# A change to a kernel

A Trainium2 kernel in raw Bass. Each change is traced through the code before it is run; then its result is given, and at the end why.

## The inputs

From the reference program:

~~~python
D_MODEL = 1024
BATCH = 1
SEQ = 1024
DEPTH = 2
GRID_W = 64
CTX_LEN = 256
Q_BLOCK = 128
ROPE_BASE = 10000.0
RMS_EPS = 1e-6
LN_EPS = 1e-5
MLA_HEADS = 8
MLA_Q_LORA = 384
MLA_KV_LORA = 256
MLA_NOPE = 64
MLA_ROPE = 32
MLA_V = 64
MLA_QK = MLA_NOPE + MLA_ROPE
MLA_SCALE = MLA_QK ** -0.5
HEAD_DIM = 64
GQA_HEADS = 8
GQA_KV_HEADS = 2
GQA_GROUP = GQA_HEADS // GQA_KV_HEADS
GQA_SCALE = HEAD_DIM ** -0.5
MIX_WIDTH = MLA_HEADS * MLA_V + GQA_HEADS * HEAD_DIM
IN_SPLITS = (MLA_Q_LORA,
             MLA_Q_LORA + MLA_KV_LORA,
             MLA_Q_LORA + MLA_KV_LORA + MLA_ROPE,
             MLA_Q_LORA + MLA_KV_LORA + MLA_ROPE + GQA_HEADS * HEAD_DIM,
             MLA_Q_LORA + MLA_KV_LORA + MLA_ROPE + (GQA_HEADS + GQA_KV_HEADS) * HEAD_DIM)
IN_COLS = MLA_Q_LORA + MLA_KV_LORA + MLA_ROPE + (GQA_HEADS + 2 * GQA_KV_HEADS) * HEAD_DIM
N_GROUPS = 4
EXPERTS_PER_GROUP = 8
N_EXPERTS = N_GROUPS * EXPERTS_PER_GROUP
TOP_K = 2
D_FF_EXPERT = 512
MOE_BLOCK = 128
def setup_inputs(seed: int = 0) -> dict:
    key = jax.random.key(seed)
    ks = jax.random.split(key, 26)
    f32 = jnp.float32
    L, D = DEPTH, D_MODEL
    def nrm(k, shape, scale):
        return jax.random.normal(k, shape, f32) * scale
    return {
        "x": nrm(ks[0], (BATCH, SEQ, D), 1.0),
        "c": nrm(ks[1], (BATCH, D), 1.0),
        "ctx": nrm(ks[2], (BATCH, CTX_LEN, D), 1.0),
        "c_ctx": nrm(ks[3], (D,), 1.0),
        "w_ada": nrm(ks[4], (L, D, 6 * D), D ** -0.5),
        "b_ada": nrm(ks[5], (L, 6 * D), 0.02),
        "w_in": nrm(ks[6], (L, D, IN_COLS), D ** -0.5),
        "g_q_a": 1.0 + nrm(ks[7], (L, MLA_Q_LORA), 0.02),
        "w_q_b": nrm(ks[8], (L, MLA_Q_LORA, MLA_HEADS * MLA_QK), MLA_Q_LORA ** -0.5),
        "g_kv_a": 1.0 + nrm(ks[9], (L, MLA_KV_LORA), 0.02),
        "w_kv_b": nrm(ks[10], (L, MLA_KV_LORA, MLA_HEADS * (MLA_NOPE + MLA_V)), MLA_KV_LORA ** -0.5),
        "g_gqa_q": 1.0 + nrm(ks[11], (L, HEAD_DIM), 0.02),
        "g_gqa_k": 1.0 + nrm(ks[12], (L, HEAD_DIM), 0.02),
        "w_o": nrm(ks[13], (L, MIX_WIDTH, D), MIX_WIDTH ** -0.5 * BETA),
        "ln1_g": 1.0 + nrm(ks[14], (L, D), 0.02),
        "ln1_b": nrm(ks[15], (L, D), 0.02),
        "w_router_grp": nrm(ks[16], (L, D, N_GROUPS), D ** -0.5),
        "b_router_grp": nrm(ks[17], (L, N_GROUPS), 0.01),
        "w_router_exp": nrm(ks[18], (L, D, N_EXPERTS), D ** -0.5),
        "b_router_exp": nrm(ks[19], (L, N_EXPERTS), 0.01),
        "w_gate": nrm(ks[20], (L, N_EXPERTS, D, D_FF_EXPERT), D ** -0.5),
        "w_up": nrm(ks[21], (L, N_EXPERTS, D, D_FF_EXPERT), D ** -0.5),
        "w_down": nrm(ks[22], (L, N_EXPERTS, D_FF_EXPERT, D), D_FF_EXPERT ** -0.5 * BETA),
        "ln2_g": 1.0 + nrm(ks[23], (L, D), 0.02),
        "ln2_b": nrm(ks[24], (L, D), 0.02),
    }
def setup_inputs(seed=0):
    import zlib
    import numpy as np
    out = dict(_drawn_inputs(seed))
    spreads = {}
    factors = {'ctx': 4.284,
     'g_q_a': 8.0,
     'g_kv_a': 8.0,
     'g_gqa_q': 8.0,
     'g_gqa_k': 8.0,
     'b_router_grp': 8.0,
     'b_router_exp': 6.266}
    for name, (base, spread) in spreads.items():
        noise = np.random.default_rng([zlib.crc32(name.encode()), seed]).standard_normal(out[name].shape)
        drawn = base * np.exp(spread * noise) if base else spread * noise
        out[name] = __import__('jax').numpy.asarray(drawn.astype(out[name].dtype))
    for name, factor in factors.items():
        out[name] = (out[name] * factor).astype(out[name].dtype)
    return out
~~~

## The kernel

This version passes the check below. Parts that the changes do not touch are left out, as marked.

~~~python
import numpy as np
import concourse.bass as bass
from concourse import mybir
from contextlib import ExitStack, contextmanager
F32 = mybir.dt.float32
I32 = mybir.dt.int32
F32R = mybir.dt.float32r
ALU = mybir.AluOpType
ACT = mybir.ActivationFunctionType
AX = mybir.AxisListType
P = 128
D = 1024
# ... lines 13 to 15 left out
KC = D // P
CT = CTX // P
LT = SEQ // P
NT = CT + LT
# ... lines 20 to 24 left out
QK = NOPE + ROPE
# ... lines 26 to 34 left out
NGRP, PER, NE, TOPK, FF = 4, 8, 32, 2, 512
ALPHA = (2.0 * DEPTH) ** 0.25
BIG = 1.0e30
def n_blocks(tiles):
    return (tiles * P * TOPK + NE * (P - 1)) // P
AD_N, AD_Q, AD_K, AD_BUF = 1024, 256, 2, 4
AD_STEPS = DEPTH * 6 * D // AD_N
# ... lines 42 to 47 stand in the diff
    def start(self, base):
        self.base, self.n = base, 0
    def step(self, ins):
        ins.then_inc(self.sem, 1)
        self.n += 1
        return self.base + self.n
# ... lines 54 to 61 stand in the diff
            nc.sync.sem_inc(got[-1], start)
        return got[-1]
    yield new
    nc.clear_and_free_semaphores(got)
    nc.all_engine_barrier()
def projections(nc, A, S, C, R, layer):
# ... lines 68 to 70 left out
    with ExitStack() as cx:
        new_semaphore = cx.enter_context(semaphores(nc))
        def sb(name, shape, dt=F32):
            return cx.enter_context(nc.sbuf_tensor(f"{name}{layer}", shape, dt))
        def sem(name, start=1):
            return new_semaphore(f"{name}{layer}", start)
# ... lines 77 to 111 left out
        if first_layer:
# ... lines 113 to 119 left out
            ad_small, ad_bias, ad_clear, row_clear, silu_done = sem("ad_small"), sem("ad_bias", 0), sem("ad_clear"), sem("row_clear"), sem("silu_done")
# ... lines 121 to 138 left out
        w_loaded, x_loaded, z_loaded = sem("w_loaded"), sem("x_loaded"), [sem(f"z_loaded{n}", 0) for n in range(3)]
        prep = sem("prep", 0)
        t_full, freed, hi_done = sem("t_full"), [sem("freed0"), sem("freed1")], sem("hi_done")
# ... lines 142 to 149 left out
        block = cx.enter_context(nc.Block())
# ... lines 151 to 159 left out
        def _(sp):
# ... lines 161 to 223 left out
        def _(pool):
# ... lines 225 to 300 left out
        def _(act):
# ... lines 302 to 309 left out
            def load_x(t):
                if first_layer:
                    src = A["ctx"][0] if isinstance(t, int) and t < CT else A["x"][0]
                    at = t if isinstance(t, int) and t < CT else t - CT
                else:
                    src, at = S["x_s"], t
# ... lines 316 to 782 left out
def attention(nc, S, C, layer):
    G0 = H_MLA // 2
    first_layer = layer < DEPTH - 1
    U = []
# ... lines 787 to 789 left out
        for half in range(2):
            U.append((pair, CT + half * LT // 2, LT // 2, NT))
    LATENT = [u for u in range(len(U)) if U[u][3] == NT]
# ... lines 793 to 809 left out
        for v, half in ((u + 2, 0), (u + 1, 2)):
# ... lines 811 to 820 left out
    early = [0, 1] if first_layer else [0]
    begun = [(v, s) for v in early for s in range(2 * U[v][2])] + [(LATENT[1], s) for s in range(2)]
    T_BEFORE = {(v, s): early.index(v) for v in early for s in range(2 * U[v][2])}
    T_BEFORE.update({(LATENT[1], s): len(early) for s in range(2)})
    turns = list(early)
# ... lines 826 to 846 left out
    with ExitStack() as cx:
        new_semaphore = cx.enter_context(semaphores(nc))
        def sb(n, shape, dt=F32):
            return cx.enter_context(nc.sbuf_tensor(f"at_{n}{layer}", shape, dt))
        def sem(n):
            return new_semaphore(f"at_{n}{layer}", 0)
# ... lines 853 to 859 left out
        raw = sb("raw", [P, 2, 512])
# ... lines 861 to 877 left out
        block = cx.enter_context(nc.Block())
# ... lines 879 to 882 left out
        def load_q(eng, u, x):
            pair, t0, na, kb, nq = place(u)
            s = u % QR
            if pair < G0:
                src = S["q_mla"][t0:t0 + na, x, :, 2 * pair:2 * pair + 2, :]
                dst = q[0:QK, s, x, 0:na]
            else:
                h = 2 * (pair - G0)
                rows = P if x == 0 else HD
                src = S["q_gqa"][t0:t0 + na, 0:rows, h:h + 2, :]
                dst = q[0:rows, s, x, 0:na]
# ... lines 894 to 898 left out
        def _(sp):
# ... lines 900 to 945 left out
        def _(pe):
# ... lines 947 to 1021 left out
                    ins = nc.tensor.matmul(op[VD * h:VD * h + VD, 0:nq], C["ones"][:, 0:VD], acc[:, u % 2, h, 0:nq], start=True, stop=True)
# ... lines 1023 to 1051 left out
        def _(act):
# ... lines 1053 to 1078 left out
            ones = C["ones"][:, 0:1]
# ... lines 1080 to 1097 left out
        def _(dve):
# ... lines 1099 to 1143 left out
        def _(pool):
# ... lines 1145 to 1178 left out
def pool_rstd(nc, pool, C, mv, veps, rstd, mv_ready, eps_done, rstd_ready, t):
    pool.wait_ge(mv_ready, t + 2)
# ... lines 1181 to 1194 stand in the diff
        def sb(n, shape, dt=F32):
# ... lines 1196 to 1202 stand in the diff
        b_r = sb("b_r", [P, NR])
        bc = sb("bc", [P, 2, 3, D])
# ... lines 1205 to 1223 left out
        w_loaded, o_loaded = [sem(f"w_loaded{p}") for p in range(WP)], [sem(f"o_loaded{b}") for b in range(2)]
        wh_done, wl_done, oh_done, ol_done = sem("wh_done"), sem("wl_done"), sem("oh_done"), sem("ol_done")
        gate_loaded, v_loaded = [[sem(f"{n}_loaded{stream}") for stream in range(2)] for n in ("gate", "v")]
        ln_loaded, r_loaded, x_loaded = sem("ln_loaded"), sem("r_loaded"), sem("x_loaded")
# ... lines 1228 to 1232 left out
        block = cx.enter_context(nc.Block())
        def row(ap, t):
            return ap.rearrange("(t p) n -> t p n", p=P)[t + first]
        @block.sync
        def _(sp):
            def load(t):
# ... lines 1239 to 1245 stand in the diff
                sp.dma_start(tile[(slice(None),) * len(tile.shape)], C["dram"][k]).then_inc(T["loaded"], 16)
# ... lines 1247 to 1252 stand in the diff
                c0 = layer * 6 * D + part * D
                pool.dma_start(bc[:, stream, n, :], S["ada"][stream, c0:c0 + D].partition_broadcast(P)).then_inc(done, 16)
            pool.wait_ge(w_loaded[0], 16)
            pool.dma_start(ln[:, 0, :], A["ln1_g"][layer].partition_broadcast(P)).then_inc(ln_loaded, 16)
            pool.dma_start(ln[:, 1, :], A["ln1_b"][layer].partition_broadcast(P)).then_inc(ln_loaded, 16)
            for stream in streams:
                row_of(stream, 4, 2, v_loaded[stream])
                row_of(stream, 3, 1, v_loaded[stream])
                row_of(stream, 2, 0, gate_loaded[stream])
            pool.dma_start(w_r[:, :, 0:NGRP], A["w_router_grp"][layer].rearrange("(p a) n -> p a n", a=KC)).then_inc(r_loaded, 16)
            pool.dma_start(w_r[:, :, NGRP:NR], A["w_router_exp"][layer].rearrange("(p a) n -> p a n", a=KC)).then_inc(r_loaded, 16)
            pool.dma_start(b_r[:, 0:NGRP], A["b_router_grp"][layer].partition_broadcast(P)).then_inc(r_loaded, 16)
            pool.dma_start(b_r[:, NGRP:NR], A["b_router_exp"][layer].partition_broadcast(P)).then_inc(r_loaded, 16)
            for t in range(n_tiles):
                pool.wait_ge(mv_ready, t + 1)
                nc.gpsimd.tensor_tensor(veps[:, :], mv[:, 1:2], C["eps"][:, 15:16], ALU.add).then_inc(eps_done, 1)
                pool.wait_ge(eps_done, t + 1)
                nc.gpsimd.tensor_tensor(rstd[:, :], veps[:, :], C["mhalf"][:, 0:1], ALU.pow).then_inc(rstd_done, 1)
        @block.scalar
        def _(act):
            def take_o(t):
# ... lines 1274 to 1276 left out
                nc.scalar.activation(oh[:, t % 2], ot[:, t % 2], ACT.Copy).then_inc(oh_done, 1)
            def take_h(t):
                act.wait_ge(t_full, 2 * t + 1)
                if t > 0:
                    act.wait_ge(r_full, t)
                nc.scalar.activation(hT[:, 0:4, :], tp[0][:, :, :], ACT.Copy).then_inc(t_taken, 1)
                act.wait_ge(t_full, 2 * t + 2)
                nc.scalar.activation(hT[:, 4:8, :], tp[1][:, :, :], ACT.Copy).then_inc(t_taken, 1)
            def load_x(t):
                if layer == 0:
                    src = A["ctx"][0].rearrange("(t p) n -> t p n", p=P)[t] if t < n_ctx else A["x"][0].rearrange("(t p) n -> t p n", p=P)[t - n_ctx]
                else:
                    src = row(S["x_s"], t)
                act.dma_start(xt[:, :], src).then_inc(x_loaded, 16)
# ... lines 1291 to 1297 stand in the diff
            for t in range(n_tiles):
                if t > 0:
                    take_h(t - 1)
# ... lines 1301 to 1306 left out
                act.dma_start(row(S["h_s"], t), h[:, :]).then_inc(h_stored, 16)
                act.wait_ge(x1_ready, t + 1)
                act.dma_start(row(S["x_s"], t), x1[:, :]).then_inc(x1_stored, 16)
# ... lines 1310 to 1313 left out
        def _(pe):
# ... lines 1315 to 1319 left out
            def half(t, n):
# ... lines 1321 to 1331 left out
            def route(t):
# ... lines 1333 to 1335 left out
                for k in range(KC):
                    ins = nc.tensor.matmul(rp[:, 0:NR], hT[:, k, :], w_r[:, k, :], start=(k == 0), stop=(k == KC - 1))
# ... lines 1338 to 1345 stand in the diff
                        ins.then_inc(mix_full, 1)
            for t in range(1, n_tiles):
# ... lines 1348 to 1362 left out
        def _(dve):
# ... lines 1364 to 1369 left out
            def norm(t):
# ... lines 1371 to 1399 left out
                if last:
                    nc.vector.scalar_tensor_tensor(z[:, :], u[:, :], mv[:, 0:1], ln[:, 0, :], ALU.subtract, ALU.mult).then_inc(centered, 1)
# ... lines 1402 to 1410 left out
                dve.wait_ge(folded, 3 * n + 3)
# ... lines 1412 to 1418 stand in the diff
            for t in range(n_tiles):
# ... lines 1420 to 1428 left out
                norm(t)
# ... lines 1430 to 1436 stand in the diff
    MAXB = nt
    with ExitStack() as cx:
        new_semaphore = cx.enter_context(semaphores(nc))
        def sb(n, shape, dt=F32):
            return cx.enter_context(nc.sbuf_tensor(f"rt_{n}{layer}", shape, dt))
        def sem(n, start=1):
            return new_semaphore(f"rt_{n}{layer}", start)
        T = tables["tiles"]
        nj = nb + nb % 2 + 2
# ... lines 1446 to 1459 left out
        before = sb("before", [P, nt + 1, NE])
        big = sb("big", [P, NE * max(NE, nj)])
        nbk = sb("nbk", [P, NE])
        endb = sb("endb", [P, NE])
        start = sb("start", [P, NE])
        total = sb("total", [P, NE])
        pos = sb("pos", [P, nt, NE])
# ... lines 1467 to 1473 stand in the diff
        at_slot = sb("at_slot", [P, TOPK, nt, P])
        in_step = sb("in_step", [P, TOPK, nt, nj])
        nobody = sb("nobody", [P, nj])
        ids = cx.enter_context(nc.psum_tensor(f"rt_ids{layer}", [P, 512], F32))
        pp = cx.enter_context(nc.psum_tensor(f"rt_pp{layer}", [P, 512], F32))
# ... lines 1479 to 1489 stand in the diff
            nc.scalar.activation(ex[:, :, :], ex[:, :, :], ACT.Exp).then_inc(exps, 1)
            act.wait_ge(shifted, 3)
            nc.scalar.activation(e2[:, :], e2[:, :], ACT.Exp).then_inc(exps, 1)
        @block.tensor
        def _(pe):
            pe.wait_ge(cnt_ready, 2)
            nc.tensor.matmul(pp[:, 0:(nt + 1) * NE], C["ones"][:, :], before[:, :, :].rearrange("p t e -> p (t e)"), start=True, stop=False)
            nc.tensor.matmul(pp[:, 0:nt * NE], C["tri"][:, :], cnt[:, :, :].rearrange("p t e -> p (t e)"), start=False, stop=True).then_inc(prefix_done, 1)
            pe.wait_ge(slots_ready, 2)
            for k in range(TOPK):
                for t in range(nt):
                    ins = nc.tensor.matmul(ids[:, 0:nj], at_slot[:, k, t, :], in_step[:, k, t, :],
                                           start=(k == 0 and t == 0), stop=(k == TOPK - 1 and t == nt - 1))
            ins.then_inc(ids_done, 1)
        @block.vector
        def _(dve):
# ... lines 1506 to 1515 left out
            lg = LG[:, :, 0:NGRP]
# ... lines 1517 to 1543 left out
            ch.link(V.tensor_scalar(q[:, :], e2[:, :], 1.0, None, ALU.add))
            ch.link(V.reciprocal(m[:, :], q[:, :]))
# ... lines 1546 to 1552 stand in the diff
            ch.link(V.tensor_reduce(nbk[:, :], b3, AX.X, ALU.add))
            b3 = big[:, 0:NE * NE].rearrange("p (e j) -> p e j", e=NE)
            ch.link(V.tensor_tensor(b3, nbk[:, :].unsqueeze(1).to_broadcast([P, NE, NE]), T["upto"][:, :, :], ALU.mult))
            ch.link(V.tensor_reduce(endb[:, :], b3, AX.X, ALU.add))
# ... lines 1557 to 1560 left out
            for k in range(TOPK):
                ch.link(V.tensor_tensor(cnt[:, :, :], pos[:, :, :], e_of[k], ALU.mult))
                ch.link(V.tensor_reduce(dest[:, k, :], cnt[:, :, :], AX.X, ALU.add))
            ch.link(V.tensor_copy(desti[:, :, :], dest[:, :, :]))
            ch.link(V.tensor_single_scalar(desti[:, :, :], desti[:, :, :], P - 1, ALU.bitwise_and))
# ... lines 1566 to 1575 stand in the diff
                            T["slot"][:, :].unsqueeze(1).unsqueeze(1).to_broadcast([P, TOPK, nt, P]), ALU.is_equal)
            ch.link(V.tensor_tensor(in_step[:, :, :, :], dest[:, :, :].unsqueeze(3).to_broadcast([P, TOPK, nt, nj]),
                                    first[:, :].unsqueeze(1).unsqueeze(1).to_broadcast([P, TOPK, nt, nj]), ALU.is_equal))
            V.tensor_tensor(in_step[:, :, :, :], in_step[:, :, :, :],
                            T["row"][:, :, t0:NT].unsqueeze(3).to_broadcast([P, TOPK, nt, nj]), ALU.mult).then_inc(slots_ready, 1)
# ... lines 1581 to 1589 left out
            for k in range(2):
                ch.step(V.tensor_scalar(R["wi"][:, k, 0:nj], again[:, :], T["place"][:, k:k + 1], None, ALU.add))
            ch.step(V.tensor_scalar(R["blk"][:, 0:1], filled, 1.0 / P, None, ALU.mult))
            ch.step(V.tensor_copy(R["blk"][:, 1:nj + 1], expert[:, :]))
# ... lines 1594 to 1617 stand in the diff
        warm = sb("warm", [P, 1])
        hm = sb("hm", [P, FC, P])
# ... lines 1620 to 1622 left out
        tx = [cx.enter_context(nc.psum_tensor(f"ex_tx{b}_{layer}", [P, 4, P], F32)) for b in range(2)]
        th = [cx.enter_context(nc.psum_tensor(f"ex_th{b}_{layer}", [P, 4, P], F32)) for b in range(2)]
# ... lines 1625 to 1663 stand in the diff
                    pool.wait_ge(y_out, 2 * b + 4)
                    pool.indirect_dma_start(S["y_s"][:, :], bass.IndirectOffsetOnAxis(R["dst"][:, b:b + 1], 0), y[:, u, :], None,
# ... lines 1666 to 1677 stand in the diff
        @block.tensor
        def _(pe):
            def turn_x(u, loads, k):
                if k == 0:
                    pe.wait_ge(x_loaded[u], 16 * loads)
# ... lines 1683 to 1685 left out
            def turn_h(b, k):
                pe.wait_ge(hm_ready, 2 * b + k + 2)
# ... lines 1688 to 1701 left out
            def down(b, u, k):
# ... lines 1703 to 1706 left out
                for m in range(2):
# ... lines 1708 to 1717 left out
                        ins = nc.tensor.matmul(out, hl[:, 2 * k + c, :], W[0][:, c, cols], start=False, stop=(k == 1 and c == 1))
                    if k == 1:
# ... lines 1720 to 1725 stand in the diff
            with pe.Fori(0, turns) as i:
                for u in range(2):
                    b = 2 * i + u
                    with pe.If(b < n):
                        pe.wait_ge(xl_done, 2 * b + 3)
                        pe.wait_ge(silu_done, b + 1)
                        product(gp, b, u, 0)
                        pe.wait_ge(hm_ready, 2 * b + 1)
# ... lines 1734 to 1740 left out
        @block.scalar
        def _(act):
            def take_x(b, k):
                act.wait_ge(x_turned, 2 * b + k + 2)
# ... lines 1745 to 1788 stand in the diff
                dve.wait_ge(xh_done, 2 * b + k + 2)
                nc.vector.tensor_tensor(xl[:, 4 * k:4 * k + 4, :], tx[k][:, :, :], xh[:, 4 * k:4 * k + 4, :].bitcast(F32),
                                        ALU.subtract).then_inc(xl_done, 1)
            def rest_h(b, k):
                dve.wait_ge(hh_done, 2 * b + k + 2)
                nc.vector.tensor_tensor(hl[:, 2 * k:2 * k + 2, :], th[k][:, 0:2, :], hh[:, 2 * k:2 * k + 2, :].bitcast(F32),
                                        ALU.subtract).then_inc(hl_done, 1)
# ... lines 1796 to 1808 stand in the diff
                    b = 2 * i + u
                    with dve.If(b < n):
                        low(b, u, 4)
                        low(b, u, 5)
                        dve.wait_ge(silu_done, b + 2)
                        dve.wait_ge(piece_used, USES * b + 5)
                        for k in range(2):
                            S2, V2 = (t[:, :].rearrange("p (q c) -> p c q", c=FC)[:, 2 * k:2 * k + 2, :] for t in (sg, vp))
                            nc.vector.tensor_tensor(hm[:, 2 * k:2 * k + 2, :], S2, V2, ALU.mult).then_inc(hm_ready, 1)
# ... lines 1818 to 1825 left out
def combine(nc, A, S, C, R, layer, out):
    t0 = CT
    nt = NT - t0
    with ExitStack() as cx:
        new_semaphore = cx.enter_context(semaphores(nc))
        def sb(n, shape):
            return cx.enter_context(nc.sbuf_tensor(f"cb_{n}{layer}", shape, F32))
        def sem(n):
            return new_semaphore(f"cb_{n}{layer}", 0)
# ... lines 1835 to 1847 left out
        y_loaded, x_loaded = [sem(f"y_loaded{t}") for t in range(nt)], [sem(f"x_loaded{t}") for t in range(nt)]
# ... lines 1849 to 1852 left out
        block = cx.enter_context(nc.Block())
        @block.gpsimd
        def _(pool):
            def spread(t):
                pool.wait_ge(mv_ready, t + 1)
                nc.gpsimd.tensor_tensor(veps[:, :], mv[:, t % 2, 1:2], C["eps"][:, 15:16], ALU.add).then_inc(eps_done, 1)
                pool.wait_ge(eps_done, t + 1)
                nc.gpsimd.tensor_tensor(rstd[:, t % 2:t % 2 + 1], veps[:, :], C["mhalf"][:, 0:1], ALU.pow).then_inc(rstd_done, 1)
            for t in range(nt):
                spread(t)
        @block.sync
        def _(sp):
            ys = S["y_s"].rearrange("(t p k) n -> t p k n", p=P, k=TOPK)
            for t in range(nt):
                sp.dma_start(y[:, t], ys[t + t0]).then_inc(y_loaded[t], 16)
            for t in range(nt):
                sp.wait_ge(x2_ready, t + 1)
                sp.dma_start(out[0].rearrange("(t p) n -> t p n", p=P)[t], x2[:, t % 2, :]).then_inc(out_stored[t % 2], 16)
            for b in range(2):
                sp.wait_ge(out_stored[b], 16 * (nt // 2))
        @block.scalar
        def _(act):
            c0 = layer * 6 * D + 5 * D
            xs = S["x_s"].rearrange("(t p) n -> t p n", p=P)
            act.dma_start(x[:, 0, :], xs[t0]).then_inc(x_loaded[0], 16)
            act.dma_start(bc[:, 0, :], S["ada"][1, c0:c0 + D].partition_broadcast(P)).then_inc(gate_loaded, 16)
            act.dma_start(bc[:, 1, :], A["ln2_g"][layer].partition_broadcast(P)).then_inc(norm_loaded, 16)
            act.dma_start(bc[:, 2, :], A["ln2_b"][layer].partition_broadcast(P)).then_inc(norm_loaded, 16)
            for t in range(1, nt):
                act.dma_start(x[:, t, :], xs[t0 + t]).then_inc(x_loaded[t], 16)
            for t in range(nt):
                for k in range(TOPK):
                    nc.scalar.activation(dg[:, t, k, :], C["ident"][:, :], ACT.Copy, scale=R["wt"][:, k, t:t + 1]).then_inc(weights_spread, 1)
        @block.tensor
        def _(pe):
            for t in range(nt):
                pe.wait_ge(y_loaded[t], 16)
                pe.wait_ge(weights_spread, TOPK * (t + 1))
                if t >= 2:
                    pe.wait_ge(gated, 2 * (t - 1))
                for n in range(2):
                    for k in range(TOPK):
                        ins = nc.tensor.matmul(ps[t % 2][:, n * 512:(n + 1) * 512], dg[:, t, k, :], y[:, t, k, n * 512:(n + 1) * 512],
                                               start=(k == 0), stop=(k == TOPK - 1))
                    ins.then_inc(summed, 1)
        @block.vector
        def _(dve):
# ... lines 1900 to 1915 left out
            def norm(t):
                dve.wait_ge(mv_ready, t + 1)
                nc.vector.scalar_tensor_tensor(z[:, t % 2, :], u[:, t % 2, :], mv[:, t % 2, 0:1], bc[:, 1, :], ALU.subtract, ALU.mult).then_inc(centered, 1)
# ... lines 1919 to 1925 left out
            for t in range(nt):
                norm(t)
# ... lines 1928 to 1934 stand in the diff
    def dram(name, shape):
        S[name] = nc.dram_tensor(name, shape, F32, kind="Internal").ap()
# ... lines 1937 to 1948 left out
    with ExitStack() as cx:
        C = {k: cx.enter_context(nc.sbuf_tensor(f"c_{k}", list(consts[k].shape), F32)) for k in CONSTS}
        C["dram"] = consts
        R = {"lg": cx.enter_context(nc.sbuf_tensor("logits", [P, NT, NGRP + NE], F32)),
             "wt": cx.enter_context(nc.sbuf_tensor("weights", [P, TOPK, NT], F32)),
             "src": cx.enter_context(nc.sbuf_tensor("row_from", [P, NJ], I32)),
             "dst": cx.enter_context(nc.sbuf_tensor("row_to", [P, NJ], I32)),
             "wi": cx.enter_context(nc.sbuf_tensor("piece_of", [P, 2, NJ], I32)),
             "blk": cx.enter_context(nc.sbuf_tensor("blocks", [P, NJ + 1], I32))}
        loaded = cx.enter_context(nc.semaphore("consts_loaded"))
        tables_loaded = cx.enter_context(nc.semaphore("tables_loaded"))
        with nc.Block() as block:
            @block.sync
            def _(sp):
                for k in CONSTS:
                    n = len(consts[k].shape)
                    at = (slice(None),) * n
                    sp.dma_start(C[k][at], consts[k]).then_inc(loaded, 16)
                sp.wait_ge(loaded, 16 * len(CONSTS))
        for layer in range(DEPTH):
            projections(nc, A, S, C, R, layer)
            if stop == "proj":
                return S
# ... lines 1972 to 1986 stand in the diff
        "w_o", "ln1_g", "ln1_b", "w_router_grp", "b_router_grp", "w_router_exp", "b_router_exp",
        "w_gate", "w_up", "w_down", "ln2_g", "ln2_b"]
def constants():
# ... lines 1990 to 1995 left out
    def all_rows(v):
        return np.ascontiguousarray(np.broadcast_to(np.asarray(v, f), (P,) + np.shape(v)))
    c["rev"] = all_rows(np.arange(PER, 0, -1))
# ... lines 1999 to 2012 stand in the diff
        half = dim // 2
        inv = (f(ROPE_BASE) ** (-(np.arange(0, half, 2, dtype=f) / f(half)))).astype(f)
        ang = (rc[:, :, None] * inv).astype(f).astype(np.float64)
# ... lines 2016 to 2024 left out
def kernel(**inputs):
# ... lines 2026 to 2028 left out
    arrays, A, consts = {}, {}, {}
    for name in _INS:
        a = np.ascontiguousarray(inputs[name])
        arrays[f"in_{name}"] = a
        A[name] = nc.dram_tensor(f"in_{name}", a.shape, mybir.dt.from_np(a.dtype), kind="ExternalInput").ap()
    for name, a in constants().items():
        arrays[f"const_{name}"] = a
        consts[name] = nc.dram_tensor(f"const_{name}", a.shape, F32, kind="ExternalInput").ap()
# ... lines 2037 to 2040 left out
~~~

## The check

Each version is built for the chip and then run in the instruction-level simulator with its race detector on. The run must end, and the outputs must be finite and agree with the reference within bounds. A version can fail by a data race, a semaphore race, a deadlock, NaN or inf, wrong values, a read of memory that it has not written, or a refusal by the build. The simulator fills memory that was never written with NaN and refuses most reads of bytes that still belong to an earlier tile.

## Change 1, to the kernel above

~~~diff
--- before.py
+++ after.py
@@ -42,6 +42,32 @@
 NB = n_blocks(NT)
 NJ = NB + NB % 2 + 2
 FAR = 1 << 20
+PK, PIECES = 4, 6
+class Early:
+    def __init__(self, nc, cx, layer):
+        self.nc, self.cx, self.layer = nc, cx, layer
+        self.raw_full = [[nc.alloc_semaphore(f"ex_raw_full{u}{p}{layer}") for p in range(PIECES)] for u in range(2)]
+        self.first_full = [[nc.alloc_semaphore(f"ex_first_full{u}{p}{layer}") for p in range(PIECES)] for u in range(2)]
+        self.x_loaded = [nc.alloc_semaphore(f"ex_x_loaded{u}{layer}") for u in range(2)]
+        self.front = self.right("front", [P, 4, PK, FF])
+    def right(self, name, shape):
+        return self.cx.enter_context(self.nc.sbuf_tensor(f"ex_{name}{self.layer}", shape, F32, side="right"))
+    def behind(self):
+        self.back = self.right("back", [P, 2 * PIECES - 4, PK, FF])
+        self.xb = self.right("xb", [P, 2, D])
+    def raw(self, u, p):
+        n = u * PIECES + p
+        return self.front[:, n] if n < 4 else self.back[:, n - 4]
+    def semaphores(self):
+        return [s for u in range(2) for s in self.raw_full[u] + self.first_full[u]] + self.x_loaded
+def first_piece(eng, A, early, u, p):
+    expert = 0 if u == 0 else NE - 1
+    w = A["w_gate" if p < 2 else "w_up" if p < 4 else "w_down"][early.layer, expert]
+    eng.dma_start(early.raw(u, p).rearrange("p a n -> p (a n)"),
+                  w.rearrange("(i k a) n -> k i (a n)", i=P, k=2)[p % 2]).then_inc(early.first_full[u][p], 16)
+def rows_in(pool, S, R, early, u, b):
+    pool.indirect_dma_start(early.xb[:, u, :], None, S["h_s"][:, :], bass.IndirectOffsetOnAxis(R["src"][:, b:b + 1], 0),
+                            bounds_check=NT * P - 1, oob_is_err=False).then_inc(early.x_loaded[u], 16)
 class Chain:
     def __init__(self, eng, sem):
         self.eng, self.sem, self.base, self.n = eng, sem, 0, 0
@@ -54,8 +80,8 @@
     def link(self, ins):
         self.eng.wait_ge(self.sem, self.step(ins) + 1)
 @contextmanager
-def semaphores(nc):
-    got = []
+def semaphores(nc, taken=()):
+    got = list(taken)
     def new(name, start=1):
         got.append(nc.alloc_semaphore(name))
         if start:
@@ -1181,14 +1207,14 @@
     nc.gpsimd.tensor_tensor(veps[:, :], mv[:, 1:2], C["eps"][:, 15:16], ALU.add).then_inc(eps_done, 1)
     pool.wait_ge(eps_done, t + 2)
     nc.gpsimd.tensor_tensor(rstd[:, :], veps[:, :], C["mhalf"][:, 0:1], ALU.pow).then_inc(rstd_ready, 1)
-def mix_and_route(nc, A, S, C, T, LG, layer):
+def mix_and_route(nc, A, S, C, T, LG, early, layer):
     first = 0 if layer < DEPTH - 1 else CT
     n_tiles = NT - first
     n_ctx = CT - first
     streams = (0, 1) if n_ctx else (1,)
     NR = NGRP + NE
     WP = 4
-    PK = KC // WP
+    PW = KC // WP
     name = f"{layer}"
     with ExitStack() as cx:
         new_semaphore = cx.enter_context(semaphores(nc))
@@ -1196,7 +1222,7 @@
             return cx.enter_context(nc.sbuf_tensor(f"mr_{n}_{name}", shape, dt))
         def sem(n):
             return new_semaphore(f"mr_{n}_{name}", 0)
-        w_o = sb("w_o", [P, KC, D])
+        w_o = early.front[:, :, :, :].rearrange("p a b n -> p (a b n)").rearrange("p (k n) -> p k n", k=KC)
         wh = sb("wh", [P, KC, D], F32R)
         wl = sb("wl", [P, KC, D], F32R)
         w_r = sb("w_r", [P, KC, NR])
@@ -1239,7 +1265,7 @@
                 sp.dma_start(ot[:, t % 2], S["o_s"][t + first]).then_inc(o_loaded[t % 2], 16)
             load(0)
             for p in range(WP):
-                part = slice(p * PK, (p + 1) * PK)
+                part = slice(p * PW, (p + 1) * PW)
                 sp.dma_start(w_o[:, part, :], A["w_o"][layer].rearrange("(a p) n -> p a n", p=P)[:, part, :]).then_inc(w_loaded[p], 16)
             load(1)
             for k, tile in T["tiles"].items():
@@ -1247,6 +1273,10 @@
             for t in range(2, n_tiles):
                 sp.wait_ge(ol_done, t - 1)
                 load(t)
+                if t == 3:
+                    sp.wait_ge(wl_done, WP)
+                    for p in range(4):
+                        first_piece(sp, A, early, 0, p)
         @block.gpsimd
         def _(pool):
             def row_of(stream, part, n, done):
@@ -1291,7 +1321,7 @@
             load_x(0)
             take_o(0)
             for p in range(WP):
-                part = slice(p * PK, (p + 1) * PK)
+                part = slice(p * PW, (p + 1) * PW)
                 act.wait_ge(w_loaded[p], 16)
                 nc.scalar.activation(wh[:, part, :], w_o[:, part, :], ACT.Copy).then_inc(wh_done, 1)
             take_o(1)
@@ -1338,8 +1368,8 @@
                 ins.then_inc(r_full, 1)
             pe.wait_ge(ol_done, 1)
             for k in range(KC):
-                if k % PK == 0:
-                    pe.wait_ge(wl_done, k // PK + 1)
+                if k % PW == 0:
+                    pe.wait_ge(wl_done, k // PW + 1)
                 for n in range(2):
                     ins = product(0, n, k)
                     if k == KC - 1:
@@ -1412,7 +1442,7 @@
             rest_o(0)
             for p in range(WP):
                 dve.wait_ge(wh_done, p + 1)
-                part = slice(p * PK, (p + 1) * PK)
+                part = slice(p * PW, (p + 1) * PW)
                 nc.vector.tensor_tensor(wl[:, part, :], w_o[:, part, :], wh[:, part, :].bitcast(F32), ALU.subtract).then_inc(wl_done, 1)
             rest_o(1)
             dve.wait_ge(ln_loaded, 32)
@@ -1430,7 +1460,7 @@
                 if t > 0:
                     logits(t - 1)
             logits(n_tiles - 1)
-def routing(nc, S, C, tables, R, layer):
+def routing(nc, A, S, C, tables, R, early, layer):
     t0 = 0 if layer < DEPTH - 1 else CT
     nt = NT - t0
     nb = n_blocks(nt)
@@ -1467,7 +1497,6 @@
         dest = sb("dest", [P, TOPK, nt])
         desti = sb("desti", [P, TOPK, nt], I32)
         off = sb("off", [P, TOPK, nt])
-        steps_half = sb("steps_half", [P, 1])
         first = sb("first", [P, nj])
         expert = sb("expert", [P, nj])
         again = sb("again", [P, nj])
@@ -1479,11 +1508,23 @@
         step, shifted, exps = sem("step"), sem("shifted"), sem("exps")
         cnt_ready, prefix_done = sem("cnt_ready"), sem("prefix_done")
         slots_ready, ids_done, begun = sem("slots_ready"), sem("ids_done"), sem("begun", 0)
-        block = cx.enter_context(nc.Block())
+        x_cleared, rows_known = sem("x_cleared", 0), sem("rows_known", 0)
+        block = cx.enter_context(nc.Block(no_gpsimd_drain=True))
         LG = R["lg"][:, t0:NT, :]
         @block.sync
         def _(sp):
             sp.sem_inc(begun, 1)
+            for p in range(4, PIECES):
+                first_piece(sp, A, early, 0, p)
+            for p in range(PIECES):
+                first_piece(sp, A, early, 1, p)
+        @block.gpsimd
+        def _(pool):
+            nc.gpsimd.memset(early.xb[:, :, :], 0.0).then_inc(x_cleared, 1)
+            pool.wait_ge(x_cleared, 1)
+            pool.wait_ge(rows_known, 1)
+            for u in range(2):
+                rows_in(pool, S, R, early, u, u)
         @block.scalar
         def _(act):
             act.wait_ge(shifted, 2)
@@ -1546,7 +1587,7 @@
             ch.link(V.tensor_tensor(R["wt"][:, 0, 0:nt], m[:, :], pstar[:, :], ALU.mult))
             ch.link(V.tensor_tensor(R["wt"][:, 1, 0:nt], R["wt"][:, 0, 0:nt], e2[:, :], ALU.mult))
             dve.wait_ge(prefix_done, 2)
-            ch.link(V.tensor_copy(total[:, :], pp[:, nt * NE:(nt + 1) * NE]))
+            ch.link(V.tensor_tensor(total[:, :], pp[:, nt * NE:(nt + 1) * NE], T["ends"][:, :], ALU.max))
             b3 = big[:, 0:NE * MAXB].rearrange("p (e j) -> p e j", e=NE)
             ch.link(V.tensor_tensor(b3, total[:, :].unsqueeze(2).to_broadcast([P, NE, MAXB]),
                                     T["edges"][:, 0:MAXB].unsqueeze(1).to_broadcast([P, NE, MAXB]), ALU.is_gt))
@@ -1566,10 +1607,7 @@
             ch.link(V.tensor_copy(off[:, :, :], desti[:, :, :]))
             ch.link(V.tensor_tensor(dest[:, :, :], dest[:, :, :], off[:, :, :], ALU.subtract))
             filled = endb[:, NE - 1:NE]
-            ch.link(V.tensor_tensor(again[:, :], T["step_no"][:, 0:nj], filled.to_broadcast([P, nj]), ALU.is_lt))
-            b2 = again[:, :].rearrange("p (j s) -> p s j", s=2)[:, 0, :]
-            ch.link(V.tensor_reduce(steps_half[:, :], b2, AX.X, ALU.add))
-            ch.link(V.scalar_tensor_tensor(first[:, :], T["odd"][:, 0:nj], steps_half[:, 0:1], T["half"][:, 0:nj], ALU.mult, ALU.add))
+            ch.link(V.scalar_tensor_tensor(first[:, :], T["odd"][:, 0:nj], filled, T["half"][:, 0:nj], ALU.mult, ALU.add))
             ch.link(V.tensor_tensor(again[:, :], T["step_no"][:, 0:nj], filled.to_broadcast([P, nj]), ALU.is_ge))
             ch.link(V.scalar_tensor_tensor(first[:, :], again[:, :], float(FAR), first[:, :], ALU.mult, ALU.add))
             V.tensor_tensor(at_slot[:, :, :, :], off[:, :, :].unsqueeze(3).to_broadcast([P, TOPK, nt, P]),
@@ -1594,24 +1632,22 @@
             dve.wait_ge(ids_done, 2)
             ch.link(V.tensor_scalar(nobody[:, :], ids[:, 0:nj], 0.0, float(FAR), ALU.is_equal, ALU.mult))
             ch.link(V.scalar_tensor_tensor(R["dst"][:, 0:nj], ids[:, 0:nj], -1.0, nobody[:, :], ALU.add, ALU.add))
-            ch.link(V.tensor_single_scalar(R["src"][:, 0:nj], R["dst"][:, 0:nj], 1, ALU.arith_shift_right))
-def experts(nc, A, S, C, R, layer):
+            V.tensor_single_scalar(R["src"][:, 0:nj], R["dst"][:, 0:nj], 1, ALU.arith_shift_right).then_inc(rows_known, 1)
+def experts(nc, A, S, C, R, early, layer):
     nb = n_blocks(NT if layer < DEPTH - 1 else LT)
     turns = (nb + 1) // 2
     FC = FF // P
-    PK = 4
     LO0 = 5
-    PIECES, USES = 6, 5
+    USES = 5
     with ExitStack() as cx:
-        new_semaphore = cx.enter_context(semaphores(nc))
+        new_semaphore = cx.enter_context(semaphores(nc, early.semaphores()))
         def sb(n, shape, dt=F32):
             return cx.enter_context(nc.sbuf_tensor(f"ex_{n}{layer}", shape, dt))
         def sem(n, start=1):
             return new_semaphore(f"ex_{n}{layer}", start)
-        wr = sb("wr", [P, 2, PIECES, PK, FF])
         wh = sb("wh", [P, 4, PK, FF], F32R)
         wl = sb("wl", [P, 4, PK, FF], F32R)
-        xb = sb("xb", [P, 2, D])
+        xb, raw_full, x_loaded = early.xb, early.raw_full, early.x_loaded
         xh = sb("xh", [P, KC, P], F32R)
         xl = sb("xl", [P, KC, P], F32R)
         sg = sb("sg", [P, FF])
@@ -1625,39 +1661,28 @@
         gp = cx.enter_context(nc.psum_tensor(f"ex_gp{layer}", [P, FF], F32))
         vp = cx.enter_context(nc.psum_tensor(f"ex_vp{layer}", [P, FF], F32))
         yp = cx.enter_context(nc.psum_tensor(f"ex_yp{layer}", [P, D], F32))
-        raw_full = [[sem(f"raw_full{u}{p}", 0) for p in range(PIECES)] for u in range(2)]
-        x_loaded = [sem(f"x_loaded{u}", 0) for u in range(2)]
         hi_done, lo_done, piece_used = sem("hi_done"), sem("lo_done", LO0), sem("piece_used")
         x_turned, xh_done, xl_done = sem("x_turned"), sem("xh_done"), sem("xl_done")
         silu_done, hm_ready, h_turned, hh_done, hl_done = sem("silu_done"), sem("hm_ready"), sem("h_turned"), sem("hh_done"), sem("hl_done")
         y_full, y_out, y_left = sem("y_full"), sem("y_out", 2), sem("y_left", 2)
-        y_stored = [sem(f"y_stored{u}", 0) for u in range(2)]
-        x_cleared = [sem(f"x_cleared{u}") for u in range(2)]
+        y_stored, begun = [sem(f"y_stored{u}", 0) for u in range(2)], sem("begun", 0)
         block = cx.enter_context(nc.Block(no_gpsimd_drain=True))
         def filled(eng):
             return eng.value_load(R["blk"][0:1, 0:1], min_val=1, max_val=nb)
         @block.gpsimd
         def _(pool):
-            def rows_in(u, b):
-                pool.indirect_dma_start(xb[:, u, :], None, S["h_s"][:, :], bass.IndirectOffsetOnAxis(R["src"][:, b:b + 1], 0),
-                                        bounds_check=NT * P - 1, oob_is_err=False).then_inc(x_loaded[u], 16)
             def piece(u, b, p):
                 w = A["w_gate" if p < 2 else "w_up" if p < 4 else "w_down"]
                 w = w.rearrange("l e (r a) n -> (l e r) (a n)", r=2 * P)
-                pool.indirect_dma_start(wr[:, u, p].rearrange("p a n -> p (a n)"), None, w,
+                pool.indirect_dma_start(early.raw(u, p).rearrange("p a n -> p (a n)"), None, w,
                                         bass.IndirectOffsetOnAxis(R["wi"][:, p % 2, b:b + 1], 0),
                                         bounds_check=DEPTH * NE * 2 * P - 1, oob_is_err=False).then_inc(raw_full[u][p], 16)
             n = filled(pool)
-            for u in range(2):
-                pool.wait_ge(x_cleared[u], 2)
-                rows_in(u, u)
-                for p in range(PIECES):
-                    piece(u, u, p)
             for b in range(nb):
                 u = b % 2
                 with pool.If(b < n):
                     pool.wait_ge(x_turned, 2 * b + 3)
-                    rows_in(u, b + 2)
+                    rows_in(pool, S, R, early, u, b + 2)
                     for p in range(PIECES):
                         pool.wait_ge(lo_done, PIECES * b + p + LO0 + 1)
                         piece(u, b + 2, p)
@@ -1666,12 +1691,13 @@
                                             bounds_check=TOPK * NT * P - 1, oob_is_err=False).then_inc(y_stored[u], 16)
         @block.sync
         def _(sp):
+            sp.sem_inc(begun, 1)
             n = filled(sp)
             for b in range(nb):
                 u = b % 2
                 with sp.If(b < n):
                     for p in range(PIECES):
-                        sp.wait_ge(raw_full[u][p], 16 * (b // 2 + 2))
+                        sp.wait_ge(raw_full[u][p], 16 * (b // 2 + 1))
                     sp.wait_ge(x_loaded[u], 16 * (b // 2 + 2))
                     sp.wait_ge(y_stored[u], 16 * (b // 2 + 1))
                     sp.sem_inc(y_left, 1)
@@ -1720,6 +1746,7 @@
                         ins.then_inc(y_full, 1)
                     elif m == 1:
                         ins.then_inc(piece_used, 1)
+            pe.wait_ge(begun, 1)
             n = filled(pe)
             turn_x(0, 1, 0)
             turn_x(0, 1, 1)
@@ -1745,44 +1772,53 @@
                 nc.scalar.activation(xh[:, 4 * k:4 * k + 4, :], tx[k][:, :, :], ACT.Copy).then_inc(xh_done, 1)
             def high(u, p, loads, used):
                 q = (2 * u + p) % 4
-                act.wait_ge(raw_full[u][p], 16 * loads)
+                if isinstance(loads, int) and loads == 1:
+                    act.wait_ge(early.first_full[u][p], 16)
+                else:
+                    act.wait_ge(raw_full[u][p], 16 * (loads - 1))
                 if used is not None:
                     act.wait_ge(piece_used, used)
-                nc.scalar.activation(wh[:, q], wr[:, u, p], ACT.Copy).then_inc(hi_done, 1)
+                nc.scalar.activation(wh[:, q], early.raw(u, p), ACT.Copy).then_inc(hi_done, 1)
             def take_h(b, k):
                 act.wait_ge(h_turned, 2 * b + k + 2)
                 nc.scalar.activation(hh[:, 2 * k:2 * k + 2, :], th[k][:, 0:2, :], ACT.Copy).then_inc(hh_done, 1)
             def out(b, u, m):
                 act.wait_ge(y_full, 2 * b + m + 2)
                 nc.scalar.activation(y[:, u, m * 512:(m + 1) * 512], yp[:, m * 512:(m + 1) * 512], ACT.Copy).then_inc(y_out, 1)
+            def step(b, i, u):
+                used = USES * b + 2
+                nc.scalar.activation(warm[:, :], C["ones"][:, 0:1], ACT.Silu)
+                high(u, 4, i + 1, used)
+                act.wait_ge(piece_used, used + 1)
+                act.wait_ge(hm_ready, 2 * b + 1)
+                nc.scalar.activation(sg[:, :], gp[:, :], ACT.Silu).then_inc(silu_done, 1)
+                high(u, 5, i + 1, used + 1)
+                high(1 - u, 0, i + 1 + u, used + 2)
+                take_x(b + 1, 0)
+                take_h(b, 0)
+                take_h(b, 1)
+                take_x(b + 1, 1)
+                high(1 - u, 1, i + 1 + u, used + 3)
+                high(1 - u, 2, i + 1 + u, used + 4)
+                act.wait_ge(y_left, b + 1)
+                out(b, u, 0)
+                act.wait_ge(y_full, 2 * b + 3)
+                high(1 - u, 3, i + 1 + u, None)
+                out(b, u, 1)
+            act.wait_ge(begun, 1)
             n = filled(act)
+            high(0, 0, 1, None)
             take_x(0, 0)
             take_x(0, 1)
-            for p in range(4):
+            for p in range(1, 4):
                 high(0, p, 1, None)
-            with act.Fori(0, turns) as i:
+            for u in range(2):
+                step(u, 0, u)
+            with act.Fori(1, turns) as i:
                 for u in range(2):
                     b = 2 * i + u
                     with act.If(b < n):
-                        used = USES * b + 2
-                        nc.scalar.activation(warm[:, :], C["ones"][:, 0:1], ACT.Silu)
-                        high(u, 4, i + 1, used)
-                        act.wait_ge(piece_used, used + 1)
-                        act.wait_ge(hm_ready, 2 * b + 1)
-                        nc.scalar.activation(sg[:, :], gp[:, :], ACT.Silu).then_inc(silu_done, 1)
-                        high(u, 5, i + 1, used + 1)
-                        high(1 - u, 0, i + 1 + u, used + 2)
-                        take_x(b + 1, 0)
-                        take_h(b, 0)
-                        take_h(b, 1)
-                        take_x(b + 1, 1)
-                        high(1 - u, 1, i + 1 + u, used + 3)
-                        high(1 - u, 2, i + 1 + u, used + 4)
-                        act.wait_ge(y_left, b + 1)
-                        out(b, u, 0)
-                        act.wait_ge(y_full, 2 * b + 3)
-                        high(1 - u, 3, i + 1 + u, None)
-                        out(b, u, 1)
+                        step(b, i, u)
         @block.vector
         def _(dve):
             def rest_x(b, k):
@@ -1796,13 +1832,12 @@
             def low(b, u, p):
                 q = (2 * u + p) % 4
                 dve.wait_ge(hi_done, PIECES * b + p + 2)
-                nc.vector.tensor_tensor(wl[:, q], wr[:, u, p], wh[:, q].bitcast(F32), ALU.subtract).then_inc(lo_done, 1)
-            for u in range(2):
-                nc.vector.memset(xb[:, u, :], 0.0).then_inc(x_cleared[u], 1)
+                nc.vector.tensor_tensor(wl[:, q], early.raw(u, p), wh[:, q].bitcast(F32), ALU.subtract).then_inc(lo_done, 1)
             n = filled(dve)
+            low(0, 0, 0)
             rest_x(0, 0)
             rest_x(0, 1)
-            for p in range(4):
+            for p in range(1, 4):
                 low(0, 0, p)
             with dve.Fori(0, turns) as i:
                 for u in range(2):
@@ -1928,7 +1963,7 @@
                 if t + 1 < nt:
                     stats_of(t + 1)
 CONSTS = ("ident", "tri", "ones", "mhalf", "eps")
-TABLES = ("rev", "edges", "upto", "odd", "half", "step_no", "slot", "place", "row")
+TABLES = ("rev", "edges", "upto", "odd", "half", "step_no", "slot", "place", "row", "ends")
 CONSTS = ("ident", "tri", "ones", "mhalf", "eps")
 def backbone(nc, A, consts, out, stop=None):
     S = {}
@@ -1972,15 +2007,18 @@
             attention(nc, S, C, layer)
             if stop == "attn":
                 return S
-            with ExitStack() as tx:
-                tables = {"loaded": tables_loaded, "tiles": {k: tx.enter_context(nc.sbuf_tensor(f"t_{k}{layer}", list(consts[k].shape), F32)) for k in TABLES}}
-                mix_and_route(nc, A, S, C, tables, R["lg"], layer)
-                if stop == "mix":
+            with ExitStack() as lx:
+                early = Early(nc, lx, layer)
+                with ExitStack() as tx:
+                    tables = {"loaded": tables_loaded, "tiles": {k: tx.enter_context(nc.sbuf_tensor(f"t_{k}{layer}", list(consts[k].shape), F32)) for k in TABLES}}
+                    mix_and_route(nc, A, S, C, tables, R["lg"], early, layer)
+                    if stop == "mix":
+                        return S
+                    early.behind()
+                    routing(nc, A, S, C, tables, R, early, layer)
+                if stop == "route":
                     return S
-                routing(nc, S, C, tables, R, layer)
-            if stop == "route":
-                return S
-            experts(nc, A, S, C, R, layer)
+                experts(nc, A, S, C, R, early, layer)
         combine(nc, A, S, C, R, DEPTH - 1, out)
     return S
 _INS = ["x", "c", "ctx", "c_ctx", "w_ada", "b_ada", "w_in", "g_q_a", "w_q_b", "g_kv_a", "w_kv_b", "g_gqa_q", "g_gqa_k",
@@ -1999,14 +2037,15 @@
     c["edges"] = all_rows(P * np.arange(NT))
     step = np.arange(NJ)
     c["step_no"] = all_rows(P * step)
-    c["odd"] = all_rows(P * (step % 2))
-    c["half"] = all_rows(P * (step // 2))
+    c["odd"] = all_rows(step % 2)
+    c["half"] = all_rows(np.where(step % 2 == 0, P * (step // 2), -P * (step // 2 + 1)))
     c["place"] = (2 * i[:, None] + np.arange(2)).astype(f)
     c["slot"] = all_rows(i)
     tok = P * np.arange(NT) + i[:, None]
     c["row"] = (TOPK * tok[:, None, :] + np.arange(TOPK)[:, None] + 1).astype(f)
     e = np.arange(NE)
     c["upto"] = all_rows(e[:, None] >= e[None, :])
+    c["ends"] = all_rows((e == 0) | (e == NE - 1))
     pos = np.arange(SEQ)
     rc = np.stack([pos // GRID_W, pos % GRID_W]).astype(f)
     for name, dim in (("rope_mla", ROPE), ("rope_gqa", HD)):
~~~

### Trace

1. Hunks in order.
- Globals `PK, PIECES = 4, 6`; class `Early` with 12+12+2 semaphores, `front` [P,4,4,512], later `back` [P,8,4,512] and `xb` [P,2,1024], all on `side="right"`; helpers `first_piece` and `rows_in`.
- `semaphores(nc, taken)` also clears and frees semaphores handed in.
- `mix_and_route`: `w_o` becomes a view of `front`; local `PK` becomes `PW`; sync loads four pieces at `t == 3`.
- `routing`: `steps_half` dropped; sync loads eight pieces; Pool clears `xb` and gathers blocks 0 and 1; `total` takes a max with `ends`; the `first` formula is new; the `src` write increments `rows_known`.
- `experts`: first loads removed, `raw_full` counts shifted by one, `begun` added, first turn unrolled on Scalar, `low(0,0,0)` moved ahead.
- `backbone` and constants: `lx` scope, `ends`, `odd`, `half`.

2. Shapes. `front` holds 4·4·512 = 8192 floats per partition, which is KC·D = 8·1024, so the `w_o` view covers it. `raw(u,p)` gives n = 0..3 in `front` and 4..11 as `back[0..7]`; `back` has 2·6−4 = 8 entries. No index leaves its tensor. Printed uses of `PK` in the mix are all renamed (`PW` = 2), and the experts' local `PK` was already 4.

3. Does `first_piece` deliver what the indirect `piece` would? Gate: 1024 = 128·2·4 rows, `(a n)` = 2048. Down: 512 = 128·2·2 rows, `(a n)` = 2·1024 = 2048. Element [k][i] is row 2i+k of the 256-row view, and `place` is `2 * i[:, None] + np.arange(2)`, with column `p % 2` in both. Same bytes, merged strides contiguous.

4. Are `w_o` bytes overwritten while still read? At t = 3 sync has waited `ol_done` ≥ 2, then `wl_done` ≥ `WP` = 4. Each `wl_done` follows the Vector subtraction, which waited `wh_done` ≥ p+1, so Scalar's reads are finished too. The printed readers of `w_o` are those two. Vector issues the four `wl` parts before `rest_o(1)`, so no new cycle appears. t = 3 is reached for 10 and for 8 tiles. Loads of o queued behind this wait need nothing from the new pieces.

5. Block order. `filled` is in rows, because `step_no` = 128·step is compared with it and `blk` is `filled`/P. Lines 1557 to 1560 are left out, so that unit rests on these printed uses. Even step j takes row 128·(j//2). Odd step takes `filled` − 128·(j//2+1). With n = 5: blocks 0,4,1,3,2. With n = 4: 0,3,1,2. Each block occurs once. Steps past n get 2^20 added; even less 128·27 that exceeds every destination.

6. The unrolled turn runs steps 0 and 1 without `If`; can n be 1? `ends` is 1 for experts 0 and 31, and `max` makes their totals at least 1, so each gets a block and n ≥ 2. Step 0 is block 0, expert 0; step 1 is the last block, expert 31: the experts `first_piece` hardcodes.
Can n now exceed nb? Layer 0: 2560 rows, nb = (2560+4064)//128 = 51. With both end experts empty: floor(20+30·127/128) + 2 = 49+2 = 51. With one empty: 50+1 = 51. Layer 1: 47 against 45+2 or 46+1. It fits.
An empty block has `ids` 0, so `dst` = 2^20−1 and `src` = 524287, beyond 1279: rows stay zero and nothing is stored.

7. The max itself: `pp` in PSUM and `ends` [P,32] in SBUF is one PSUM input, legal on VectorE. `ends` is in `TABLES`, so the loop over `T["tiles"].items()` loads it. The wait on `T["loaded"]` is in lines left out; whether its threshold follows `len(TABLES)` cannot be read.

8. Pool in routing. The memset increments `x_cleared`, Pool waits 1, then `rows_known` 1, then gathers into both halves. `rows_known` follows the `src` write, which follows a linked `dst`. That chain count also covers the earlier `ch.step` writes of `wi` and `blk`. `h_s` was stored in the mix; its final `h_stored` wait falls in lines 1310 to 1313, left out. Both gathers may outlive the block, but their semaphores are in `early`, not cleared until the experts end, and they write `xb`, which stays allocated.

9. Are the sync loads in routing safe in memory? `back` is allocated after the mix closed with its barrier; pieces still in flight from the mix write `front` only. In the experts Scalar waits `first_full` before each first read, and Vector reads after `hi_done`. All twelve are waited: (0,0..3) in the prologue, (0,4),(0,5),(1,0..3) in step 0, (1,4),(1,5) in step 1. None is cleared while pending.

10. Counts. Pool's `piece(u, b+2, p)` is now the first increment of `raw_full`. Step 1 calls `high(0, 0, 2)`: waits 16, met by `piece(0, 2, 0)`. In the loop, i = 1, u = 0: `high(0,4,2)` waits 16; `high(1,0,2)` waits `raw_full[1][0]` ≥ 16, from `piece(1,3,0)`. i = 10, u = 1: `high(0,0,12)` waits 176 = 11 loads, blocks 2..22 even, and the reader is block 22. For the last b = n−1, block b+1 was loaded at turn n−2, which exists as n ≥ 2. Sync waits 16·(b//2+1), the load for b+2; `x_loaded` keeps +2 because the early gather also increments it. The DMA page of the Trainium skill warns that when two DMAs in flight share one semaphore, a wait for the first one's count can pass before it has fully landed; here a reload waits `x_turned` ≥ 2b+3 or `lo_done`, both behind the earlier full count.

11. Start values: could a wait be met before sync adds them? PE and Scalar wait `begun`, incremented by sync after all its start increments. Vector's first wait, `hi_done` ≥ 2, needs Scalar's increment; Pool's `x_turned` ≥ 3 needs PE's. The removed `x_cleared` waits went with their memsets.

12. Deadlock in the reordered prologue? Scalar: `high(0,0)` needs only `first_full`; then `take_x` needs PE's turns, which need `x_loaded` ≥ 16, already issued. Vector: `low(0,0,0)` needs `hi_done` 2, then `rest_x` needs `xh_done`. The `lo_done` order remains 0,1,2,3, so Pool's first reload at 6 = 5+1 is piece 0. In step 1, `y_left` ≥ 2 is met by its start.

13. Space. Experts exchange `wr` 96 KiB and `xb` 8 KiB for the same 104 KiB. The mix exchanges 32 KiB for 32, plus 128 bytes of `ends`. Routing gains 104 KiB beside printed tiles of a few tens of KiB. The right stack closes in reverse order under `lx`. Whether the allocator treats `side="right"` this way is not shown.

14. Weighing. No fault was found. The riskiest new access is the overwrite of `w_o` by `first_piece` in the mix, closed by `sp.wait_ge(wl_done, WP)`; next are the unguarded first two steps, closed by the `ends` maximum. Remaining doubt lies in the unseen table wait and store wait. The forecast is that the version will pass.

Verdict before the run: it passes the check (chance of passing: 83 in 100).

### Result

The version passed the check. It also gave the right result on a Trainium2 chip.

## Why change 1 passed

A near version failed with a semaphore race:

~~~text
SemaphoreRace: Activation (I-11275) waits for semaphore $119 ex_x_turned0 >= 2, which can be met by SP (I-8433) (incremented it to 1), PE (I-10977) (incremented it to 2) and also by PE (I-10977) (incremented it to 2), PE (I-10981) (incremented it to 3): on hardware the wait may pass after either.
~~~

From that version to this one (the hunks that bear on the fault; 5 others are left out):

~~~diff
--- before.py
+++ after.py
@@ -1665,5 +1666,5 @@
         silu_done, hm_ready, h_turned, hh_done, hl_done = sem("silu_done"), sem("hm_ready"), sem("h_turned"), sem("hh_done"), sem("hl_done")
         y_full, y_out, y_left = sem("y_full"), sem("y_out", 2), sem("y_left", 2)
-        y_stored = [sem(f"y_stored{u}", 0) for u in range(2)]
+        y_stored, begun = [sem(f"y_stored{u}", 0) for u in range(2)], sem("begun", 0)
         block = cx.enter_context(nc.Block(no_gpsimd_drain=True))
         def filled(eng):
@@ -1691,4 +1692,5 @@
         @block.sync
         def _(sp):
+            sp.sem_inc(begun, 1)
             n = filled(sp)
             for b in range(nb):
@@ -1745,4 +1747,5 @@
                     elif m == 1:
                         ins.then_inc(piece_used, 1)
+            pe.wait_ge(begun, 1)
             n = filled(pe)
             turn_x(0, 1, 0)
@@ -1780,4 +1786,25 @@
                 act.wait_ge(y_full, 2 * b + m + 2)
                 nc.scalar.activation(y[:, u, m * 512:(m + 1) * 512], yp[:, m * 512:(m + 1) * 512], ACT.Copy).then_inc(y_out, 1)
+            def step(b, i, u):
+                used = USES * b + 2
+                nc.scalar.activation(warm[:, :], C["ones"][:, 0:1], ACT.Silu)
+                high(u, 4, i + 1, used)
+                act.wait_ge(piece_used, used + 1)
+                act.wait_ge(hm_ready, 2 * b + 1)
+                nc.scalar.activation(sg[:, :], gp[:, :], ACT.Silu).then_inc(silu_done, 1)
+                high(u, 5, i + 1, used + 1)
+                high(1 - u, 0, i + 1 + u, used + 2)
+                take_x(b + 1, 0)
+                take_h(b, 0)
+                take_h(b, 1)
+                take_x(b + 1, 1)
+                high(1 - u, 1, i + 1 + u, used + 3)
+                high(1 - u, 2, i + 1 + u, used + 4)
+                act.wait_ge(y_left, b + 1)
+                out(b, u, 0)
+                act.wait_ge(y_full, 2 * b + 3)
+                high(1 - u, 3, i + 1 + u, None)
+                out(b, u, 1)
+            act.wait_ge(begun, 1)
             n = filled(act)
             high(0, 0, 1, None)
~~~

`semaphores` issues each start value with `nc.sync.sem_inc(got[-1], start)`, and `x_turned` starts at 1. In the old kernel PE's first `x_loaded` wait was held behind Pool's `pool.wait_ge(x_cleared[u], 2)`: Vector's memset plus a start from sync, created after the start of `x_turned`. So PE could not begin before the starts had landed.

The change moves the first gathers into routing. Their increments to `x_loaded` may be present before the experts' block begins, so that wait no longer orders PE behind sync. The near version shows this. Its message names `ex_x_turned0 >= 2`: SP's start (I-8433) plus PE's I-10977 can meet it, or PE's I-10977 and I-10981 can, since nothing orders the start before PE's increments. The second way would only let Activation in one turn later, but the checker refuses the wait because PE's I-10981 is ordered neither after the wait nor after SP's start, one of the two increments that the wait counted.

Here `begun` is created with start 0 after the other starts. Sync runs `sp.sem_inc(begun, 1)`, and both PE and Activation run `wait_ge(begun, 1)` first. Vector's `hi_done` wait needs Activation's increment, and Pool's `x_turned` ≥ 3 needs PE's two, so both follow. The rule is that an increment which a wait did not count, and which could meet it in place of one that it counted, must be ordered after the wait or after the increments that the wait counted. The near version on a chip: not run.

The trace in hindsight. The forecast was right. Step 11 decided it: "PE and Scalar wait `begun`, incremented by sync after all its start increments", with Vector and Pool shown to follow. It did not say that the removed `x_cleared` wait had carried this order before, and step 14 ranked the `w_o` overwrite as the riskiest place instead.



Steps 5, 7 and 8 rested partly on left-out lines (the unit of `filled`, the table wait, the last `h_stored` wait), and step 13 on the allocator's handling of `side="right"`. The pass settles these for the build and the checker; the chip gave the right result in its run.

To carry over. When first loads move out of a block into an earlier one, check whether the removed waits also ordered other engines behind the block's semaphore start increments; if so, each engine that can now run ahead, and whose increments could meet a wait in place of a start, must be ordered after those starts again, for example by its own wait on their issuer or through another engine that has one.
